# Layer step: cross-attention, retention, spatial gating, output projection and final norm

A Trainium2 kernel in Tile, and a series of changes to it. Each change is traced through the code, then its result is given.

The kernel runs one layer step over 544 tokens, kept feature-major in two halves of 272. Most projections use a seven-product scheme on 2×2 blocks: each `product` is 24 TensorE matmuls over hi/lo F32R pairs into a PSUM tile of tag `Y` or `X`, while `ahead` splits the next weight unit on ScalarE and VectorE. Raw weights arrive by DMA, most of them in three `raw` slots, and large SBUF blocks of successive phases share single slots by tag, as `mem[0]` and `mem[1]` do with `A["12"]` under `12h` and `12l`. Order comes from tracked data dependencies and slot releases, and `put` also keeps instructions in program order on their engine while `fixed[0]` is true. The tail squares and sums the result, spreads the row factors through PSUM, scales the sixteen blocks of each half and stores them.

## The inputs

The reference program's inputs, by name, type and shape:

~~~text
x_prompt: float32 [1, 512, 2048]
x_sample: float32 [1, 32, 2048]
mem_prompt: float32 [1, 256, 2048]
state_ret: float32 [1, 1, 8, 128, 128]
cache_mem_k: float32 [1, 1, 256, 4, 128]
cache_mem_v: float32 [1, 1, 256, 4, 128]
g_norm: float32 [1, 2048]
w_in: float32 [1, 2048, 6656]
g_ret: float32 [1, 1024]
g_gmlp: float32 [1, 512]
w_s: float32 [1, 4, 128, 128]
b_s: float32 [1, 4, 128]
g_mem: float32 [1, 2048]
w_mem_kv: float32 [1, 2048, 1024]
w_out: float32 [1, 2048, 2048]
g_final: float32 [2048]
~~~

## The kernel

This version passes the check below. Parts that the changes do not touch are left out, as marked.

~~~python
from contextlib import ExitStack
from itertools import chain, zip_longest
import concourse.bass as bass
import concourse.tile as tile
from concourse import mybir
from concourse._compat import with_exitstack
F32 = mybir.dt.float32
F32R = mybir.dt.float32r
AF = mybir.ActivationFunctionType
ALU = mybir.AluOpType
AX = mybir.AxisListType
P = 128
D = 2048
KT = 16
TP = 512
TS = 32
T = TP + TS
TH = T // 2
RH = 8
GG = 4
XH = 4
MEM = 256
EPS = 1e-6
DH = 128
KS = 8
GAMMA = [1.0 - 2.0 ** (-5.0 - h) for h in range(RH)]
C_RQ, C_RK, C_RV, C_RG = 0, 1024, 2048, 3072
C_GU, C_GV, C_GG, C_AQ, C_AG = 4096, 4608, 5120, 5632, 6144
PAIRS = ([(f"xa{h}", C_AQ + h * P, C_AG + h * P) for h in range(XH)]
# ... lines 30 to 32 left out
NO = 8
CAT = (["xa0", "xa1", "xa2", "xa3", "r4", "r5", "g0", "g2"] + ["r0", "r1", "r2", "r3", "r6", "r7", "g1", "g3"])
ORDER = [n for n, _, _ in PAIRS] + [f"o{i}" for i in range(NO)]
K_ID, K_TRI, K_KA, K_KD, K_KS, K_QD, K_QD2, K_COS, K_SIN, K_ALL = (
    0, 128, 256, 264, 272, 280, 288, 296, 840, 1384)
G_MEM, G_NORM, G_RET, G_FIN, G_ALL = 0, KT, 2 * KT, 2 * KT + RH, 3 * KT + RH
# ... lines 39 to 62 left out
def step_kernel(ctx: ExitStack, tc: tile.TileContext, a, o):
    nc = tc.nc
    fixed = [True]
    def put(instruction):
        if fixed[0]:
            tc.keep_in_program_order(instruction)
    def copy(out, in_, scale=1.0):
        put(nc.scalar.activation(out=out, in_=in_, func=AF.Copy, scale=scale))
    def tt(out, in0, in1, op):
        put(nc.vector.tensor_tensor(out=out, in0=in0, in1=in1, op=op))
    def stt(out, in0, scalar, in1, op0, op1):
        put(nc.vector.scalar_tensor_tensor(out=out, in0=in0, scalar=scalar, in1=in1, op0=op0, op1=op1))
    def matmul(out, lhsT, rhs, start, stop, **more):
        put(nc.tensor.matmul(out, lhsT=lhsT, rhs=rhs, start=start, stop=stop, **more))
    const = ctx.enter_context(tc.tile_pool(name="const", bufs=1))
    wp = ctx.enter_context(tc.tile_pool(name="wp", bufs=3))
    ap = ctx.enter_context(tc.tile_pool(name="ap", bufs=1))
    dp = ctx.enter_context(tc.tile_pool(name="dp", bufs=1, space=bass.MemoryType.DRAM))
    pmm = ctx.enter_context(tc.tile_pool(name="pmm", bufs=2, space=bass.MemoryType.PSUM))
    psm = ctx.enter_context(tc.tile_pool(name="psm", bufs=2, space=bass.MemoryType.PSUM))
    ct = const.tile([P, K_COS], F32, name="ct")
    gall = const.tile([P, G_ALL], F32, name="gall")
    gm, gn = gall[:, G_MEM:G_MEM + KT], gall[:, G_NORM:G_NORM + KT]
    gret, gfin = gall[:, G_RET:G_RET + RH], gall[:, G_FIN:G_FIN + KT]
    mhalf = const.tile([P, 8], F32, name="mhalf")
    ones = const.tile([P, P], F32, name="ones")
    ident = ct[:, K_ID:K_ID + P]
    tri = ct[:, K_TRI:K_TRI + P]
    cat = [dp.tile([P, 2, KS, TH], F32, name=f"cat{i}") for i in range(2)]
    cats = {b: dp.tile([P, KS, TH], F32, name=f"cat{b}") for b in ("S1", "S2", "S3", "S4")}
    def halves(x):
        return x.rearrange("p (g t) -> p g t", g=2)
    def keep(name, x):
        k = CAT.index(name)
        nc.sync.dma_start(out=cat[k // KS][:, :, k % KS], in_=halves(x))
    def acc(tag, name):
        return pmm.tile([P, 512], F32, tag=tag, name=name)
    def small(name):
        return psm.tile([P, 1024], F32, tag="sm", name=name)
    def tokens(t):
        return P if t < 4 else TS
    def token_tiles(t0, t1):
        return [(t, min(t + P, t1)) for t in range(t0, t1, P)]
    def rsqrt(out, in_, n):
        nc.gpsimd.tensor_tensor(out=out, in0=in_, in1=mhalf[0:n, 0:1].to_broadcast([n, in_.shape[1]]), op=ALU.pow)
    def split(hi, lo, src):
        copy(hi, src)
        tt(lo, src, hi.bitcast(F32), ALU.subtract)
    A = {}
    def new_block(b, name):
        at = "S3" if b == "21" else b
        if b == "S4":
            t = ap.tile([P, 2, KS, TH], F32R, tag="S4", name=f"{name}S4")
            A[b] = [t[:, 0], t[:, 1]]
        else:
            A[b] = [ap.tile([P, KS, TH], F32R, tag=f"{at}{u}", name=f"{name}{b}{u}") for u in "hl"]
        return A[b]
    def raw_weight(name):
        return wp.tile([P, KS, 2, P], F32, tag="raw", name=name, bufs=3)
    def unit(name, shape=None):
        shape = shape or [P, KS, P]
        return (wp.tile(shape, F32R, tag="whi", name=f"h_{name}", bufs=3), wp.tile(shape, F32R, tag="wlo", name=f"l_{name}", bufs=3))
    W = {}
    def load_half(i, half):
        if i < len(ORDER):
            w = W.setdefault(ORDER[i], {})
            if half not in w:
                if i + half == 0:
                    w[half] = ap.tile([P, KS, 2, P], F32, tag="S3h", name="wxa0_0")
                else:
                    w[half] = raw_weight(f"w{ORDER[i]}_{half}")
                nc.sync.dma_start(out=w[half].rearrange("p k b c -> p (k b c)"), in_=a["w"][i, half])
    def sources(name, key):
        w = W[name]
        r1, r2 = w[0], w[1]
        if key == "t2":
            tt(r1[:, :, 0, :], r1[:, :, 1, :], r1[:, :, 0, :], ALU.subtract)
            w["T2"] = wp.tile([P, KS, P], F32, tag="tmp", name=f"{name}T2", bufs=1)
            tt(w["T2"], r2[:, :, 1, :], r1[:, :, 0, :], ALU.subtract)
            return w["T2"]
        if key == "t1":
            tt(r2[:, :, 0, :], r2[:, :, 0, :], w["T2"], ALU.subtract)
            return r1[:, :, 0, :]
        if key == "t3":
            tt(r1[:, :, 1, :], r2[:, :, 1, :], r1[:, :, 1, :], ALU.subtract)
            return r1[:, :, 1, :]
        return {"11": r1[:, :, 0, :], "12": r1[:, :, 1, :], "21": r2[:, :, 0, :], "22": r2[:, :, 1, :],
                "t4": r2[:, :, 0, :]}[key]
    SEVEN = ("11", "21", "t2", "t1", "t3", "22", "t4")
    FOUR = {"xa0": (), "o0": ("11", "12", "21", "22"),
            f"o{NO - 1}": ("11", "21", "t2", "t1", "22", "t3", "t4")}
    units = [(n, key) for n in ORDER for key in FOUR.get(n, SEVEN)]
    begun, done = [], [0]
    def begin():
        if len(begun) < len(units):
            name, key = units[len(begun)]
            load_half(ORDER.index(name), 0)
            load_half(ORDER.index(name), 1)
            src = sources(name, key)
            u = unit(f"{name}{key}")
            copy(u[0], src)
            begun.append((src, u))
    def ahead():
        if done[0] < len(units):
            if done[0] == len(begun):
                begin()
            name, key = units[done[0]]
            src, u = begun[done[0]]
            tt(u[1], src, u[0].bitcast(F32), ALU.subtract)
            W[name][key] = u
            done[0] += 1
            begin()
    def multiply(ps, w, x, start, middle=None):
        for k in range(KS):
            if middle and k == 3:
                middle()
            for j, (ww, xx) in enumerate(((w[0], x[0]), (w[0], x[1]), (w[1], x[0]))):
                matmul(ps[:, 0:TH], lhsT=ww[:, k, :], rhs=xx[:, k, :], start=start and k == 0 and j == 0,
                                 stop=k == KS - 1 and j == 2, skip_group_check=True)
    def product(ps, name, key, b, start, middle=None):
        ahead()
        multiply(ps, W[name][key], A[b], start, middle)
    def part(name):
        return wp.tile([P, TH], F32, tag="part", name=name, bufs=3)
    def project(name, make, other=iter(()), drain=True):
        i = ORDER.index(name)
        load_half(i + 1, 0)
        x0 = make(f"{name}_0")
        y, x = acc("Y", f"{name}y"), acc("X", f"{name}x")
        product(y, name, "11", "11", True)
        u1 = part(f"{name}u1")
        copy(u1, y[:, 0:TH])
        next(other, None)
        product(x, name, "21", "12", True)
        tt(x0[:, 0:TH], u1, x[:, 0:TH], ALU.add)
        next(other, None)
        product(y, name, "t2", "S2", False)
        u2 = part(f"{name}u2")
        copy(u2, y[:, 0:TH])
        next(other, None)
        z = acc("X", f"{name}z")
        product(z, name, "t1", "S1", True)
        p5 = part(f"{name}p5")
        copy(p5, z[:, 0:TH])
        next(other, None)
        product(y, name, "t3", "S3", False)
        x1 = make(f"{name}_1")
        tt(x1[:, TH:T], p5, y[:, 0:TH], ALU.add)
        load_half(i + 1, 1)
        next(other, None)
        product(z, name, "22", "S4", False)
        tt(x1[:, 0:TH], u2, z[:, 0:TH], ALU.add)
        next(other, None)
        product(y, name, "t4", "22", False)
        copy(x0[:, TH:T], y[:, 0:TH])
        if drain:
            for _ in other:
                pass
        return x0, x1
    def together(*parts):
        for steps in zip_longest(*parts):
            yield
    def silu2(x, th):
        put(nc.scalar.activation(out=th, in_=x, func=AF.Tanh, scale=0.5))
        stt(x, th, 1.0, x, ALU.add, ALU.mult)
    def token_sums(ps, at, x, tiles, start, stop):
        for i, (t0, t1) in enumerate(tiles):
            matmul(ps[0:t1 - t0, at + i:at + i + 1], lhsT=x[:, t0:t1], rhs=ones[:, 0:1], start=start and i == 0, stop=stop,
                             skip_group_check=True)
    def token_factors(sums, name):
        n, m = sums.shape
        r = const.tile([P, 8], F32, tag="factors", name=name, bufs=2)
        put(nc.vector.tensor_scalar(out=r[0:n, 0:m], in0=sums, scalar1=1.0 / D, scalar2=EPS, op0=ALU.mult, op1=ALU.add))
        rsqrt(r[0:n, 0:m], r[0:n, 0:m], n)
        return r
    def diagonals(r, n, m, pool, name):
        d = pool.tile([n, m, n], F32, name=name)
        tt(d, ident[0:n, 0:n].unsqueeze(1).to_broadcast([n, m, n]), r[0:n, 0:m].unsqueeze(2).to_broadcast([n, m, n]),
           ALU.mult)
        return d
    def to_all_partitions(ps, d):
        n, m, _ = d.shape
        for i in range(0, m, 4):
            k = min(4, m - i)
            matmul(ps[:, i * n:(i + k) * n], lhsT=ones[0:n, :], rhs=d[0:n, i:i + k].rearrange("p i t -> p (i t)"),
                   start=True, stop=True)
# ... lines 249 to 254 left out
    def plain(name, end, between):
        ps = {}
        for j, (k, c, g) in enumerate(((0, 0, 0), (0, 1, 0), (0, 1, 1), (0, 0, 1), (1, 0, 0), (1, 1, 0), (1, 1, 1), (1, 0, 1))):
            if j % 2 == 0:
                ahead()
            if k == 0:
                ps[c, g] = acc("YX"[j % 2], f"{name}p{j}")
            multiply(ps[c, g], W[name][f"{k + 1}{c + 1}"], A[f"{g + 1}{k + 1}"], k == 0)
            if k == 1:
                end(c, g, ps[c, g])
            between(j)
    with tc.tile_pool(name="mkv", bufs=1, reuse_waits="tile") as mkv, ExitStack() as ctx_x:
        mkT_p = mkv.tile([P, XH, MEM], F32, name="mkT_p")
        mv_p = mkv.tile([P, 2, 512], F32, name="mv_p")
        pb = ctx_x.enter_context(tc.tile_pool(name="pb", bufs=1, reuse_waits="tile"))
        with tc.tile_pool(name="pa", bufs=1, reuse_waits="tile") as pa:
            mem = [ap.tile([P, KS, MEM], F32, tag=f"12{u}", name=f"mem{u}") for u in "hl"]
            mm = [[ap.tile([P, KS, MEM], F32R, tag=f"S{2 - i}{u}", name=f"mm{i}{u}") for u in "hl"] for i in range(2)]
            rm_bc = pa.tile([P, MEM], F32, name="rm_bc")
            r_bc = pa.tile([P, T], F32, name="r_bc")
            xk = [ap.tile([P, 2, KS, TH], F32, tag="S4", name="x0"), pb.tile([P, 2, KS, TH], F32, name="x1")]
            ssx = pa.tile([P, 6], F32, name="ssx")
            def load_mem(k0, k1):
                nc.sync.dma_start(out=mem[k0 // KS][:, k0 % KS:k0 % KS + k1 - k0], in_=a["mem"][:, k0:k1])
            def load_x(k0, k1):
                nc.sync.dma_start(out=xk[k0 // KS][:, :, k0 % KS:k0 % KS + k1 - k0], in_=a["xH"][:, :, k0:k1])
            def load_kv(which, q, pieces=1, tag=None):
                if tag:
                    r = ap.tile([P, 4, 512], F32, tag=tag, name=f"{which}{q}")
                else:
                    r = wp.tile([P, 4, 512], F32, tag="raw", name=f"{which}{q}", bufs=3)
                n = 4 // pieces
                for u in range(0, 4, n):
                    if which == "wk" and q == 0:
                        load_mem(u, u + n)
                    nc.sync.dma_start(out=r[:, u:u + n].rearrange("p k c -> p (k c)"),
                                      in_=a[which][q, :, u * 512:(u + n) * 512])
                return r
            def unit_kv(name, src):
                u = unit(name, [P, 2, 512])
                split(u[0], u[1], src)
                return u
            def halve(x, k):
                while k > 2:
                    k //= 2
                    tt(x[:, 0:k], x[:, 0:k], x[:, k:2 * k], ALU.add)
                s = part("sqm")[:, 0:MEM]
                tt(s, x[:, 0], x[:, 1], ALU.add)
                return s
            xt = {}
            def load_tokens(t):
                n = tokens(t)
                if t < 4:
                    xt[t] = ap.tile([P, D], F32, tag=("S3h", "S3l", "11h", "11l")[t], name=f"xt{t}")
                    nc.sync.dma_start(out=xt[t], in_=a["x"][t * P:t * P + n])
                else:
                    xt[t] = (wp.tile([TS, D // 2], F32, tag="tmp", name="xt4a", bufs=1),
                             const.tile([TS, D // 2], F32, tag="cs", name="xt4b"))
                    for i, x in enumerate(xt[t]):
                        nc.sync.dma_start(out=x, in_=a["x"][t * P:t * P + n, i * D // 2:(i + 1) * D // 2])
            def square_x(t):
                if t < 4:
                    put(nc.scalar.activation(out=xt[t], in_=xt[t], func=AF.Square, accum_out=ssx[:, t:t + 1]))
                else:
                    for i, x in enumerate(xt[t]):
                        put(nc.scalar.activation(out=x, in_=x, func=AF.Square, accum_out=ssx[0:TS, t + i:t + i + 1]))
                    tt(ssx[0:TS, t:t + 1], ssx[0:TS, t:t + 1], ssx[0:TS, t + 1:t + 2], ALU.add)
            def block(b, src):
                hi, lo = new_block(b, "A")
                for k in range(0, KS, 4):
                    u = slice(k, k + 4)
                    split(hi[:, u], lo[:, u], src[:, u])
            mem_tiles = token_tiles(0, MEM)
            wk = [load_kv("wk", 0, 2)]
            load_mem(4, 8)
# ... lines 330 to 352 left out
            def square_mem(u, n):
                i, ks = u // 4, slice(u % 4 * 2, u % 4 * 2 + 2 * n)
                put(nc.scalar.activation(out=mem[i][:, ks], in_=mem[i][:, ks], func=AF.Square))
# ... lines 356 to 373 left out
            def value_unit(v):
                if v < 8:
                    vu[v] = unit_kv(f"v{v}", wv[v // 2][:, v % 2 * 2:v % 2 * 2 + 2])
# ... lines 377 to 394 left out
            vps = small("vps")
            def value(v, part=None):
                for k in range(2 * v, 2 * v + 2) if part is None else (2 * v + part,):
                    for m in range(2):
                        for j, (mi, wi) in enumerate(((0, 0), (0, 1), (1, 0))):
                            matmul(vps[:, m * 512:(m + 1) * 512],
                                   lhsT=mm[k // KS][mi][:, k % KS, m * P:(m + 1) * P], rhs=vu[v][wi][:, k - 2 * v],
                                   start=(k == 0 and j == 0), stop=(k == KT - 1 and j == 2))
            def scale_x(i, k0, k1):
                for k in range(k0, k1):
                    stt(xk[i][:, :, k], xk[i][:, :, k], gn[:, KS * i + k:KS * i + k + 1], halves(r_bc), ALU.mult, ALU.mult)
            def split_x(i, k0, k1):
                if k0 == 0:
                    new_block(f"1{i + 1}", "A")
                h = A[f"1{i + 1}"]
                split(h[0][:, k0:k1], h[1][:, k0:k1], xk[i][:, 0, k0:k1])
# ... lines 411 to 425 left out
            to_all_partitions(ps, d)
            copy(r_bc, ps[:, 0:T])
            value(4, 1)
            square_mem(6, 2)
            scale_x(0, 0, 4)
            value_unit(6)
            for h in range(XH):
                copy(mkT_p[:, h], kps[h][:, 0:MEM])
            value(5)
            value_unit(7)
# ... lines 436 to 440 left out
            first = const.tile([P, 2, T], F32, tag="cs", name="Xxa0")
            pair = first[:, 0, :], first[:, 1, :]
            (h11, h21), (h12, h22) = ((x[:, 0], x[:, 1]) for x in xk)
            fps = {}
            def first_products(i, c, g):
                if i == 0:
                    fps[c, g] = acc("YX"[c], f"xa0p{c}{g}")
                for k in range(KS):
                    matmul(fps[c, g][:, 0:TH], lhsT=W["xa0"][i][:, k, c, :], rhs=xk[i][:, g, k],
                           start=i + k == 0, stop=i * k == KS - 1)
                if i:
                    copy(pair[c][:, g * TH:(g + 1) * TH], fps[c, g][:, 0:TH])
            load_half(1, 0)
            load_half(1, 1)
            first_products(0, 0, 1)
            scale_x(1, 0, 4)
            scale_x(1, 4, 8)
            first_products(0, 1, 1)
            block("22", h22)
            part1 = halve(mem[1], KS)
            first_products(0, 0, 0)
            split_x(1, 0, 4)
            split_x(1, 4, 8)
            ahead()
            first_products(0, 1, 0)
            tt(h11, h11, h21, ALU.subtract)
            ps = small("rm_ps")
            token_sums(ps, 512, part0, mem_tiles, True, False)
            token_sums(ps, 512, part1, mem_tiles, False, True)
            rm = token_factors(ps[:, 512:514], "rm")
            tt(h21, h21, h22, ALU.add)
            d = diagonals(rm, P, 2, pa, "rm_d")
            ahead()
            block("S1", h21)
            first_products(1, 0, 1)
            for m in range(2):
                copy(mv_p[:, m], vps[:, m * 512:(m + 1) * 512], scale=rm[:, m:m + 1])
            first_products(1, 1, 1)
            to_all_partitions(ps, d)
            copy(rm_bc, ps[:, 0:MEM])
            tt(h22, h22, h11, ALU.subtract)
            for h in range(XH):
                tt(mkT_p[:, h], mkT_p[:, h], rm_bc, ALU.mult)
            block("S2", h22)
            first_products(1, 0, 0)
            nc.sync.dma_start(out=o["cache_k"], in_=mkT_p)
            nc.sync.dma_start(out=o["cache_v"].rearrange("(m p) c -> p m c", p=P), in_=mv_p)
            first_products(1, 1, 0)
            def last_sums():
                block("S3", h11)
                yield
                tt(h12, h12, h22, ALU.subtract)
                yield
                block("S4", h12)
                put(nc.vector.tensor_scalar(out=gret, in0=gret, scalar1=0.5, scalar2=None, op0=ALU.mult))
                yield
            sums_left = last_sums()
        with tc.tile_pool(name="px", bufs=1, reuse_waits="tile") as px:
            def attend(h, aq, sg):
                hs = slice(h * P, (h + 1) * P)
                mkT_s = px.tile([P, MEM], F32, tag="mk", name=f"mk{h}")
                nc.sync.dma_start(out=mkT_s, in_=a["ck"][:, h])
                silu2(sg, px.tile([P, T], F32, tag="th", name=f"xth{h}"))
                yield
                pr = px.tile([P, 5, MEM], F32, tag="pr", name=f"pr{h}")
                st = px.tile([P, 3, 5], F32, tag="st", name=f"st{h}", bufs=2)
                for (t0, t1) in ((0, 4), (4, 5)):
                    n = tokens(t0)
                    ps = small(f"sc{h}_{t0}")
                    for t in range(t0, t1):
                        matmul(ps[0:n, (t - t0) * MEM:(t - t0 + 1) * MEM],
                                         lhsT=aq[:, t * P:t * P + n], rhs=mkT_p[:, h] if t < 4 else mkT_s, start=True, stop=True)
                    put(nc.vector.tensor_reduce(
                        out=st[0:n, 0, t0:t1],
                        in_=ps[0:n, 0:(t1 - t0) * MEM].rearrange("p (t m) -> p t m", m=MEM),
                        axis=AX.X, op=ALU.max, negate=True))
                    put(nc.vector.tensor_scalar(out=st[0:n, 0, t0:t1], in0=st[0:n, 0, t0:t1], scalar1=DH ** -0.5,
                                            scalar2=None, op0=ALU.mult))
# ... lines 519 to 529 left out
                mv_s = px.tile([P, 2, P], F32, tag="mk", name=f"mv{h}")
                nc.sync.dma_start(out=mv_s, in_=a["cv"][:, :, hs])
                pT = []
                for m in range(2):
# ... lines 534 to 537 left out
                    pT.append(px.tile([P, T], F32, tag=("pT", "th")[m], name=f"pT{h}{m}"))
# ... lines 539 to 548 left out
            for h in range(XH):
                other = chain(other, attend(h, *pair))
                if h + 1 < XH:
                    pair = project(f"xa{h + 1}", lambda name: px.tile([P, T], F32, tag="X", name=f"X{name}", bufs=3), other, False)
# ... lines 553 to 555 left out
    with tc.tile_pool(name="pr", bufs=1, reuse_waits="tile") as pr_:
        stats = [pr_.tile([P, 5, 8], F32, name=f"stats{i}") for i in range(2)]
        for s_ in stats:
            nc.vector.memset(s_, 1.0)
        def tmp(name):
            return pr_.tile([P, 5, P], F32, tag="tmp", name=name, bufs=3)
        def flat(t):
            return t.rearrange("p t e -> p (t e)")[:, 0:T]
        cs = const.tile([P, 2, T], F32, tag="cs", name="cs")
        nc.scalar.dma_start(out=cs, in_=a["table"][:, K_COS:].rearrange("p (u t) -> p u t", u=2))
        cos, sin = cs[:, 0, :], cs[:, 1, :]
        def rope(x, name):
            sw = flat(tmp(f"sw_{name}"))
            copy(sw[0:64], x[64:128])
            copy(sw[64:128], x[0:64])
            tt(x, x, cos, ALU.mult)
            tt(sw, sw, sin, ALU.mult)
            tt(x, x, sw, ALU.add)
        first_k = pr_.tile([P, 5, P], F32, tag="kn", name="kN0")
        first_v = pr_.tile([P, 5, P], F32, tag="v", name="vN0", bufs=2)
        kept = {}
        def scores(h, q, k):
# ... lines 578 to 596 left out
            kN = pr_.tile([P, 5, P], F32, tag="kn", name=f"kN{h}") if h else first_k
# ... lines 598 to 600 left out
        def retain(h, x, sg):
# ... lines 602 to 609 left out
            v = pr_.tile([P, 5, P], F32, tag="v", name=f"vN{h}", bufs=2) if h else first_v
# ... lines 611 to 617 left out
            S = pr_.tile([P, 6, P], F32, tag="S", name=f"S{h}")
            nc.sync.dma_start(out=S[:, 4, :], in_=a["state_ret"][h])
            copy(S[:, 0, :], pu[:, 0:P])
            for t in range(1, 4):
                stt(S[:, t, :], S[:, t - 1, :], gam ** P, pu[:, t * P:(t + 1) * P], ALU.mult, ALU.add)
            stt(S[:, 5, :], S[:, 4, :], gam ** TS, pu[:, 512:640], ALU.mult, ALU.add)
            nc.sync.dma_start(out=o["state_p"][h], in_=S[:, 3, :])
            nc.sync.dma_start(out=o["state_s"][h], in_=S[:, 5, :])
            yield
            yield
            po = small(f"po{h}")
            for t in range(5):
                n = tokens(t)
                nc.tensor.matmul(po[0:n, t * P:(t + 1) * P], lhsT=sT[0:n, t * P:t * P + n], rhs=v[0:n, t, :],
                                 start=True, stop=(t == 0))
                if t > 0:
                    nc.tensor.matmul(po[0:n, t * P:(t + 1) * P], lhsT=q[:, t * P:t * P + n],
                                     rhs=S[:, t - 1 if t < 4 else 4, :], start=False, stop=True)
            s_ = stats[h % 2]
            bn = pr_.tile([P, 5, 6], F32, tag="bn", name=f"bn{h}", bufs=2)
            for t in range(5):
                n = tokens(t)
                nc.vector.bn_stats(out=bn[0:n, t, :], in_=po[0:n, t * P:(t + 1) * P])
                nc.vector.bn_aggr(out=s_[0:n, t, 0:2], in_=bn[0:n, t, :])
            nc.vector.tensor_scalar(out=s_[:, :, 2], in0=s_[:, :, 1], scalar1=ct[:, K_QD2 + h:K_QD2 + h + 1],
                                    scalar2=EPS, op0=ALU.mult, op1=ALU.add)
            rsqrt(s_[:, :, 3], s_[:, :, 2], P)
            yield
            nc.vector.tensor_scalar(out=s_[:, :, 4], in0=s_[:, :, 3], scalar1=ct[:, K_QD + h:K_QD + h + 1],
                                    scalar2=None, op0=ALU.mult)
            on = tmp(f"on{h}")
            for t in range(5):
                n = tokens(t)
                nc.vector.tensor_scalar(out=on[0:n, t, :], in0=po[0:n, t * P:(t + 1) * P], scalar1=s_[0:n, t, 0:1],
                                        scalar2=s_[0:n, t, 4:5], op0=ALU.subtract, op1=ALU.mult)
            yield
            pt = small(f"pt{h}")
            for t in range(5):
                n = tokens(t)
                nc.tensor.transpose(pt[:, t * P:t * P + n], on[0:n, t, :], ident[0:n, 0:n])
            stt(sg, pt[:, 0:T], gret[:, h:h + 1], sg, ALU.mult, ALU.mult)
            keep(f"r{h}", sg)
        def make_vg(name):
            return pr_.tile([P, T], F32, tag="vg", name=f"X{name}", bufs=3)
        other = iter(())
        for h in range(RH):
            q, k = project(f"qk{h}", lambda name: pr_.tile([P, T], F32, tag="qk", name=f"X{name}", bufs=4), other, False)
            x, sg = project(f"vg{h}", make_vg, chain(other, scores(h, q, k)))
            other = retain(h, x, sg)
        gv0 = const.tile([P, 2, T], F32, tag="cs", name="Xgv0")
        gvT = list(project("gv0", lambda name: gv0[:, int(name[-1]), :], other, False))
    with tc.tile_pool(name="pg", bufs=1, reuse_waits="tile") as pg:
        gg_bc = pg.tile([P, 512], F32, name="gg_bc")
        bs_bc = pg.tile([P, 512], F32, name="bs_bc")
        wsT = pg.tile([P, GG, P], F32, name="wsT")
        nc.sync.dma_start(out=wsT, in_=a["wsT"])
        nc.scalar.dma_start(out=gg_bc, in_=a["g_gmlp"].to_broadcast([P, 512]))
        nc.scalar.dma_start(out=bs_bc, in_=a["b_s"].to_broadcast([P, 512]))
        def make(name):
            return pg.tile([P, T], F32, tag="X", name=f"X{name}", bufs=5)
        def cat_sums(k):
            c = pg.tile([P, 2, 2, TH], F32, tag="c", name=f"cats{k}", bufs=2)
            for i in range(2):
                nc.sync.dma_start(out=c[:, i], in_=cat[i][:, :, k])
            b11, b21, b12, b22 = (c[:, i, g] for i in range(2) for g in range(2))
            sums(b11, b21, b12, b22, (b22, b11, b21, b12))
            for b, x in zip(("S1", "S2", "S3", "S4"), (b22, b11, b21, b12)):
                nc.sync.dma_start(out=cats[b][:, k], in_=x)
        def sums(b11, b21, b12, b22, out):
            s1, s2, s3, s4 = out
            tt(s1, b21, b22, ALU.add)
            tt(s3, b11, b21, ALU.subtract)
            tt(s2, s1, b11, ALU.subtract)
            tt(s4, b12, s2, ALU.subtract)
        def in_turn(*steps):
            for step in steps:
                for f in step:
                    f()
                yield
        gvT += project("gv1", make, together(other, in_turn((), (lambda: cat_sums(0),), (), (lambda: cat_sums(1),))))
        gvN = pg.tile([P, 5, 512], F32, name="gvN")
        tt(wsT, wsT, tri.unsqueeze(1).to_broadcast([P, GG, P]), ALU.mult)
        def rows_of_v():
            stats = {}
            for t in range(6):
                if t < 5:
# ... lines 704 to 707 left out
                    bn = pg.tile([P, 12], F32, tag="bn", name=f"gbn{t}", bufs=2)
# ... lines 709 to 722 left out
        def load_block(b):
            hi, lo = new_block(b, "C")
            src = cats[b] if b in cats else cat[int(b[1]) - 1][:, int(b[0]) - 1]
            nc.sync.dma_start(out=lo[:, 0:K7].bitcast(F32), in_=src[:, 0:K7])
        def split_block(b):
            hi, lo = A[b]
            for u in (slice(0, 4), slice(4, K7)):
                split(hi[:, u], lo[:, u], lo[:, u].bitcast(F32))
        def split_last(b, x):
            split(A[b][0][:, K7], A[b][1][:, K7], x)
        def load(b):
            return lambda: load_block(b)
        def cut(b):
            return lambda: split_block(b)
        def total(k):
            return lambda: cat_sums(k)
        gates = {}
        def gate_steps(g, gu, gate):
            silu2(gate, pg.tile([P, T], F32, tag="th", name=f"gth{g}"))
# ... lines 742 to 747 left out
            s = pg.tile([P, T], F32, tag="s", name=f"s{g}")
# ... lines 749 to 772 left out
        zfirst = const.tile([P, 2, 2, TH], F32, tag="cs", name="z0")
        x7 = {f"{g + 1}{i + 1}": gates[2 + i][:, g * TH:(g + 1) * TH] for i in range(2) for g in range(2)}
        nc.sync.dma_start(out=zfirst, in_=a["xH"][:, :, 0:2])
        s7 = pg.tile([P, 4, TH], F32, tag="c", name="s7", bufs=2)
        def between(j):
# ... lines 778 to 787 left out
            elif j == 3:
                split_block("S2")
                split_last("S2", s7[:, 1])
            elif j == 4:
                load_half(ORDER.index("o1"), 1)
            elif j == 5:
                split_block("S1")
                split_last("S1", s7[:, 0])
            elif j == 6:
                split_block("S3")
                split_last("S3", s7[:, 2])
        def end(c, g, ps):
            z = zfirst[:, g, c]
            tt(z, ps[:, 0:TH], z, ALU.add)
# ... lines 802 to 804 left out
        z0 = dp.tile([P, 2, 2, TH], F32, name="z0d")
        nc.sync.dma_start(out=z0, in_=zfirst)
    with tc.tile_pool(name="po", bufs=1, reuse_waits="tile") as po_:
        zT = po_.tile([P, 2, KT, TH], F32, name="zT")
        ss = const.tile([P, 2, T], F32, tag="cs", name="ss")
        def squares(fp, g, cols=(0, 1)):
            ts = slice(g * TH, (g + 1) * TH)
            for c in cols:
                z = zT[:, g, 2 * fp + c]
                if fp == 0:
                    put(nc.scalar.activation(out=ss[:, c, ts], in_=z, func=AF.Square))
                else:
                    s = part(f"sq{fp}{c}{g}")
                    put(nc.scalar.activation(out=s, in_=z, func=AF.Square))
                    tt(ss[:, c, ts], ss[:, c, ts], s, ALU.add)
                copy(z, z, scale=gfin[:, 2 * fp + c:2 * fp + c + 1])
        TQ = TH // 4
        class Finish:
            def __init__(self, g):
                self.g, self.tiles = g, [(t, t + TQ) for t in range(g * TH, (g + 1) * TH, TQ)]
            def sum(self, x, start, stop):
                if start:
                    self.ps = small(f"fin{self.g}")
                token_sums(self.ps, 600, x, self.tiles, start, stop)
            def factors(self, meanwhile=lambda: None):
                r = token_factors(self.ps[0:TQ, 600:604], f"rf{self.g}")
                meanwhile()
                self.d = diagonals(r, TQ, 4, po_, f"df{self.g}")
            def spread(self):
                to_all_partitions(self.ps, self.d)
            def rows(self, k0, k1):
                z = zT[:, self.g, k0:k1]
                tt(z, z, self.ps[:, 0:TH].unsqueeze(1).to_broadcast([P, k1 - k0, TH]), ALU.mult)
                nc.sync.dma_start(out=o["y"][:, self.g, k0:k1], in_=z)
        def last_square(c, g):
            s = po_.tile([P, T], F32, tag="last", name=f"last{c}{g}", bufs=1)
            z = zT[:, g, 2 * NO - 2 + c]
            tt(s[:, g * TH:(g + 1) * TH], z, z, ALU.mult)
            copy(z, z, scale=gfin[:, 2 * NO - 2 + c:2 * NO - 1 + c])
            return s
        def join(g):
            ts = slice(g * TH, (g + 1) * TH)
            tt(ss[:, 0, ts], ss[:, 0, ts], ss[:, 1, ts], ALU.add)
        nc.sync.dma_start(out=zT[:, :, 0:2], in_=z0)
        for fp in range(1, NO):
            name = f"o{fp}"
            i = ORDER.index(name)
            load_half(i + 1, 0)
            ks = slice(2 * fp, 2 * fp + 2)
            nc.sync.dma_start(out=zT[:, :, ks], in_=a["xH"][:, :, ks])
            def add(c, g, ps):
                z = zT[:, g, 2 * fp + c]
                tt(z, ps[:, 0:TH], z, ALU.add)
            y, x = acc("Y", f"{name}y"), acc("X", f"{name}x")
            product(y, name, "11", "11", True)
            add(0, 0, y)
            product(x, name, "21", "12", True)
            add(0, 0, x)
            if fp == 1:
                squares(0, 0)
                squares(0, 1)
            product(y, name, "t2", "S2", False)
            add(1, 0, y)
            x = acc("X", f"{name}z")
            product(x, name, "t1", "S1", True)
            add(1, 1, x)
            if fp < NO - 1:
                product(y, name, "t3", "S3", False)
                add(1, 1, y)
                load_half(i + 1, 1)
                product(x, name, "22", "S4", False)
                add(1, 0, x)
                product(y, name, "t4", "22", False)
                add(0, 1, y)
                squares(fp, 0)
                squares(fp, 1)
            else:
                fixed[0] = True
                f0, f1 = Finish(0), Finish(1)
                squares(fp, 0, (0,))
                join(0)
                product(x, name, "22", "S4", False)
                add(1, 0, x)
                s = last_square(1, 0)
                def sums0():
                    f0.sum(ss[:, 0], True, False)
                    f0.sum(s, False, True)
                product(y, name, "t3", "S3", False, sums0)
                f0.factors()
                add(1, 1, y)
                squares(fp, 1, (1,))
                join(1)
                product(y, name, "t4", "22", False, f0.spread)
                f0.rows(0, 4)
                f0.rows(4, 8)
                f1.sum(ss[:, 0], True, False)
                add(0, 1, y)
                s = last_square(0, 1)
                f1.sum(s, False, True)
                f1.factors(lambda: f0.rows(8, 12))
                f0.rows(12, 16)
                for _ in range(9):
                    matmul(x[:, 0:P], lhsT=ones, rhs=ones, start=True, stop=True)
                f1.spread()
                for k0, k1 in ((0, 4), (4, 8), (8, 12), (12, 14), (14, 15), (15, 16)):
                    f1.rows(k0, k1)
_OUTS = [("y", (P, 2, KT, TH)), ("state_p", (RH, P, P)), ("cache_k", (P, XH, MEM)), ("cache_v", (MEM, 512)),
         ("state_s", (RH, P, P)), ("state_v", (TS, 512))]
def laid_out(i):
    import numpy as np
    def feature_major(x):
        return np.ascontiguousarray(x.T.reshape(KT, P, x.shape[0]).transpose(1, 0, 2))
    def weight(w, c0, c1):
        w = np.stack([w[:, c0:c0 + P], w[:, c1:c1 + P]], 1)
        return w.reshape(2, KS, P, 2 * P).transpose(0, 2, 1, 3).reshape(2, P, KS * 2 * P)
    r = {"table": constant_table()}
    w_in, w_out, w_kv = i["w_in"][0], i["w_out"][0], i["w_mem_kv"][0]
    w_out = w_out.reshape(KT, P, D)[[{"r": 0, "g": 8, "x": 12}[n[0]] + int(n[-1]) for n in CAT]].reshape(D, D)
    r["w"] = np.stack([weight(w_in, c0, c1) for _, c0, c1 in PAIRS]
                      + [weight(w_out, 256 * f, 256 * f + P) for f in range(NO)])
    for n, c0 in (("wk", 0), ("wv", 512)):
        r[n] = np.ascontiguousarray(w_kv[:, c0:c0 + 512].reshape(4, 4, P, 512).transpose(0, 2, 1, 3)).reshape(4, P, 2048)
    r["mem"] = feature_major(i["mem_prompt"][0])
    r["x"] = np.concatenate([i["x_prompt"][0], i["x_sample"][0]], 0)
    r["xH"] = np.ascontiguousarray(feature_major(r["x"]).reshape(P, KT, 2, TH).transpose(0, 2, 1, 3))
    r["ck"] = np.ascontiguousarray(i["cache_mem_k"][0, 0].transpose(2, 1, 0))
    r["cv"] = np.ascontiguousarray(i["cache_mem_v"][0, 0].reshape(2, P, 512).transpose(1, 0, 2))
    r["state_ret"] = np.ascontiguousarray(i["state_ret"][0, 0])
    r["wsT"] = np.ascontiguousarray(i["w_s"][0].transpose(2, 0, 1))
    r["b_s"] = np.ascontiguousarray(i["b_s"][0].reshape(1, 512))
    r["g_gmlp"] = np.ascontiguousarray(i["g_gmlp"][0].reshape(1, 512))
    r["gains"] = np.ascontiguousarray(np.concatenate(
        [g.reshape(-1, P) for g in (i["g_mem"][0], i["g_norm"][0], i["g_ret"][0], i["g_final"])], 0).T)
    return r
def kernel(**inputs):
# ... lines 940 to 944 left out
    for name, v in laid_out({k: np.asarray(v) for k, v in inputs.items()}).items():
        arrays[f"in_{name}"] = v
        a[name] = nc.dram_tensor(f"in_{name}", v.shape, mybir.dt.from_np(v.dtype), kind="ExternalInput").ap()
    for name, shape in _OUTS:
        o[name] = nc.dram_tensor(f"out_{name}", shape, F32, kind="ExternalOutput").ap()
# ... lines 950 to 958 left out
~~~

## The check

Each version is built for the chip and then run in the instruction-level simulator with its race detector on. The run must end, and the outputs must be finite and agree with the reference within bounds. A version can fail by a data race (a PSUM bank conflict among them), a semaphore race, a deadlock, NaN or inf, wrong values, a read of memory that it has not written, or a refusal by the build. The simulator fills memory that was never written with NaN and refuses most reads of bytes that still belong to an earlier tile. Tile gives a tile its slot at its first write; tiles of one tag take their slots in the order in which the code first writes them, while other ready work may be reordered; a deadlock over slots is found when the kernel is built.

## Change 1, to the kernel above

~~~diff
--- before.py
+++ after.py
@@ -295,12 +295,10 @@
                 split(u[0], u[1], src)
                 return u
             def halve(x, k):
-                while k > 2:
+                while k > 1:
                     k //= 2
                     tt(x[:, 0:k], x[:, 0:k], x[:, k:2 * k], ALU.add)
-                s = part("sqm")[:, 0:MEM]
-                tt(s, x[:, 0], x[:, 1], ALU.add)
-                return s
+                return x[:, 0]
             xt = {}
             def load_tokens(t):
                 n = tokens(t)
@@ -470,8 +468,6 @@
             rm = token_factors(ps[:, 512:514], "rm")
             tt(h21, h21, h22, ALU.add)
             d = diagonals(rm, P, 2, pa, "rm_d")
-            ahead()
-            block("S1", h21)
             first_products(1, 0, 1)
             for m in range(2):
                 copy(mv_p[:, m], vps[:, m * 512:(m + 1) * 512], scale=rm[:, m:m + 1])
@@ -479,10 +475,12 @@
             to_all_partitions(ps, d)
             copy(rm_bc, ps[:, 0:MEM])
             tt(h22, h22, h11, ALU.subtract)
+            block("S2", h22)
+            ahead()
+            first_products(1, 0, 0)
+            block("S1", h21)
             for h in range(XH):
                 tt(mkT_p[:, h], mkT_p[:, h], rm_bc, ALU.mult)
-            block("S2", h22)
-            first_products(1, 0, 0)
             nc.sync.dma_start(out=o["cache_k"], in_=mkT_p)
             nc.sync.dma_start(out=o["cache_v"].rearrange("(m p) c -> p m c", p=P), in_=mv_p)
             first_products(1, 1, 0)
@@ -812,10 +810,10 @@
             for c in cols:
                 z = zT[:, g, 2 * fp + c]
                 if fp == 0:
-                    put(nc.scalar.activation(out=ss[:, c, ts], in_=z, func=AF.Square))
+                    nc.scalar.activation(out=ss[:, c, ts], in_=z, func=AF.Square)
                 else:
                     s = part(f"sq{fp}{c}{g}")
-                    put(nc.scalar.activation(out=s, in_=z, func=AF.Square))
+                    nc.scalar.activation(out=s, in_=z, func=AF.Square)
                     tt(ss[:, c, ts], ss[:, c, ts], s, ALU.add)
                 copy(z, z, scale=gfin[:, 2 * fp + c:2 * fp + c + 1])
         TQ = TH // 4
@@ -826,9 +824,8 @@
                 if start:
                     self.ps = small(f"fin{self.g}")
                 token_sums(self.ps, 600, x, self.tiles, start, stop)
-            def factors(self, meanwhile=lambda: None):
+            def factors(self):
                 r = token_factors(self.ps[0:TQ, 600:604], f"rf{self.g}")
-                meanwhile()
                 self.d = diagonals(r, TQ, 4, po_, f"df{self.g}")
             def spread(self):
                 to_all_partitions(self.ps, self.d)
@@ -879,7 +876,6 @@
                 squares(fp, 0)
                 squares(fp, 1)
             else:
-                fixed[0] = True
                 f0, f1 = Finish(0), Finish(1)
                 squares(fp, 0, (0,))
                 join(0)
@@ -901,13 +897,12 @@
                 add(0, 1, y)
                 s = last_square(0, 1)
                 f1.sum(s, False, True)
-                f1.factors(lambda: f0.rows(8, 12))
+                f0.rows(8, 12)
+                f1.factors()
                 f0.rows(12, 16)
-                for _ in range(9):
-                    matmul(x[:, 0:P], lhsT=ones, rhs=ones, start=True, stop=True)
                 f1.spread()
-                for k0, k1 in ((0, 4), (4, 8), (8, 12), (12, 14), (14, 15), (15, 16)):
-                    f1.rows(k0, k1)
+                for k in (0, 2, 4, 8, 12):
+                    f1.rows(k, k + (2 if k < 4 else 4))
 _OUTS = [("y", (P, 2, KT, TH)), ("state_p", (RH, P, P)), ("cache_k", (P, XH, MEM)), ("cache_v", (MEM, 512)),
          ("state_s", (RH, P, P)), ("state_v", (TS, 512))]
 def laid_out(i):
~~~

The change makes `halve` sum in place and return `x[:, 0]`, moves `ahead()`, `block("S1", h21)` and `block("S2", h22)`, and drops `fixed[0] = True`, some `put` calls and the nine filler matmuls from the tail. Two things are to be checked: whether `split_x` can obtain the `12h`/`12l` slots while `token_sums` still has `part0` and `part1` to read, and whether the unpinned tail keeps each `start=True` matmul first.

`halve` now returns `x[:, 0]`, so `part1` is a view of `mem[1]`, as `part0`, made in lines left out, is of `mem[0]`. The single `12h` and `12l` slots (`bufs=1`) therefore stay held until TensorE runs `token_sums`, and the first writes of `A["12"]`, a ScalarE `copy` and a VectorE `tt` in `split_x(1, 0, 4)`, wait for that. On VectorE `halve(mem[1], KS)` stands ahead of that `tt`. On TensorE `first_products(0, 0, 0)` and `first_products(0, 1, 0)` come first, reading `xk[0]` and `W["xa0"][0]`; `rm_ps` fits beside `vps` in two `sm` slots. Nothing that `token_sums` needs lies behind `split_x`, so the slots fall free.

In the tail the two `f0.sum` calls issue eight matmuls to columns 600 to 603, and only the first starts. They share the tile's second bank, where accesses are serialised in program order. The 24 matmuls of a `product` all write the same 272 columns, so they stay ordered too. `to_all_partitions` starts in the first bank; by the Trainium skill's page "PSUM — Partial Sum Buffer" that clears written bits there alone.

Verdict: it passes the check.

Result: the version passed the check.

## Change 2, on top of change 1

~~~diff
--- before.py
+++ after.py
@@ -295,10 +295,12 @@
                 split(u[0], u[1], src)
                 return u
             def halve(x, k):
-                while k > 1:
+                while k > 2:
                     k //= 2
                     tt(x[:, 0:k], x[:, 0:k], x[:, k:2 * k], ALU.add)
-                return x[:, 0]
+                s = part("sqm")[:, 0:MEM]
+                tt(s, x[:, 0], x[:, 1], ALU.add)
+                return s
             xt = {}
             def load_tokens(t):
                 n = tokens(t)
@@ -454,12 +456,12 @@
             scale_x(1, 0, 4)
             scale_x(1, 4, 8)
             first_products(0, 1, 1)
-            block("22", h22)
-            part1 = halve(mem[1], KS)
-            first_products(0, 0, 0)
             split_x(1, 0, 4)
             split_x(1, 4, 8)
+            block("22", h22)
+            first_products(0, 0, 0)
             ahead()
+            part1 = halve(mem[1], KS)
             first_products(0, 1, 0)
             tt(h11, h11, h21, ALU.subtract)
             ps = small("rm_ps")
~~~

The change puts the final sum of `halve` back into a `part` tile and reorders `split_x(1, ...)`, `block("22", h22)`, `ahead()` and `halve(mem[1], KS)` among the first products. Two things are to be checked: whether the last access to `mem[1]` comes before the first write of `A["12"]` into its slots, and whether `h12` and `h22` are split after `scale_x` and before their in-place subtractions.

`mem[1]` is `meml` under tag `12l`, and `A["12"][1]` is `A12l` under the same tag; `ap` has `bufs=1`, so one slot serves both. `split_x(1, 0, 4)` now stands before `block("22", h22)`, and `part1 = halve(mem[1], KS)` stands after `ahead()`. The first write of `A12l` is the subtract in `split`; the last accesses of `meml` are the three sums of `halve`. All are `tt` on VectorE, and `put` keeps them in program order.

The subtract waits for the slot, the slot waits for the three sums, and the sums stand behind the subtract. The stall spreads: `token_sums` needs `part1`, and `first_products(1, 0, 1)`, a reader of `W["xa0"][1]`, follows it on TensorE. The `xa1` units need VectorE as well. So that half and both `xa1` halves keep the three `raw` slots, and the load of `xa2` gets none.

At the second place `scale_x(1, 4, 8)` precedes both splits, and the subtractions into `h22` and `h12` follow them. That order holds, but the circle stops the build.

Verdict: it deadlocks.

Result: the version deadlocked.

~~~text
DeadlockException: Deadlock detected!
Tile A12l_626 (needed by I-628, InstTensorTensor from kernel.py::72) is waiting for a slot of tag '12l' of pool 'ap' (bufs=1); all of that tag's slots are held by meml_109.
Tile wxa2_0_748 (needed by I-749, InstDMACopy from kernel.py::134) is waiting for a slot of tag 'raw' of pool 'wp' (bufs=3); all of that tag's slots are held by wxa0_1_159, wxa1_0_595, wxa1_1_597.
If the tiles on a line above must be live at the same time, raise bufs= for their tag or give some of them another tag.
  line 947, in kernel: with tile.TileContext(nc) as tc:
~~~

## Change 3, to the kernel above

~~~diff
--- before.py
+++ after.py
@@ -172,16 +172,16 @@
             W[name][key] = u
             done[0] += 1
             begin()
-    def multiply(ps, w, x, start, middle=None):
+    def multiply(ps, w, x, start, middle=None, at=3):
         for k in range(KS):
-            if middle and k == 3:
+            if middle and k == at:
                 middle()
             for j, (ww, xx) in enumerate(((w[0], x[0]), (w[0], x[1]), (w[1], x[0]))):
                 matmul(ps[:, 0:TH], lhsT=ww[:, k, :], rhs=xx[:, k, :], start=start and k == 0 and j == 0,
                                  stop=k == KS - 1 and j == 2, skip_group_check=True)
-    def product(ps, name, key, b, start, middle=None):
+    def product(ps, name, key, b, start, middle=None, at=3):
         ahead()
-        multiply(ps, W[name][key], A[b], start, middle)
+        multiply(ps, W[name][key], A[b], start, middle, at)
     def part(name):
         return wp.tile([P, TH], F32, tag="part", name=name, bufs=3)
     def project(name, make, other=iter(()), drain=True):
@@ -832,6 +832,13 @@
                 self.d = diagonals(r, TQ, 4, po_, f"df{self.g}")
             def spread(self):
                 to_all_partitions(self.ps, self.d)
+                self.aside = part(f"rr{self.g}")
+                copy(self.aside, self.ps[:, 0:TH])
+            def rows_aside(self, k0, k1):
+                z = zT[:, self.g, k0:k1]
+                put(nc.gpsimd.tensor_tensor(out=z, in0=z, in1=self.aside.unsqueeze(1).to_broadcast([P, k1 - k0, TH]),
+                                            op=ALU.mult))
+                nc.sync.dma_start(out=o["y"][:, self.g, k0:k1], in_=z)
             def rows(self, k0, k1):
                 z = zT[:, self.g, k0:k1]
                 tt(z, z, self.ps[:, 0:TH].unsqueeze(1).to_broadcast([P, k1 - k0, TH]), ALU.mult)
@@ -901,13 +908,12 @@
                 add(0, 1, y)
                 s = last_square(0, 1)
                 f1.sum(s, False, True)
-                f1.factors(lambda: f0.rows(8, 12))
+                f0.rows(8, 12)
+                f1.factors()
                 f0.rows(12, 16)
-                for _ in range(9):
-                    matmul(x[:, 0:P], lhsT=ones, rhs=ones, start=True, stop=True)
                 f1.spread()
-                for k0, k1 in ((0, 4), (4, 8), (8, 12), (12, 14), (14, 15), (15, 16)):
-                    f1.rows(k0, k1)
+                for k in (0, 2, 4, 8, 12):
+                    f1.rows(k, k + (2 if k < 4 else 4))
 _OUTS = [("y", (P, 2, KT, TH)), ("state_p", (RH, P, P)), ("cache_k", (P, XH, MEM)), ("cache_v", (MEM, 512)),
          ("state_s", (RH, P, P)), ("state_v", (TS, 512))]
 def laid_out(i):
~~~

The change lets `multiply` and `product` take the position of `middle`, has `spread` copy the row factors into a `part` tile, defines `rows_aside`, and reorders and recuts the closing `rows` calls. Two things are to be checked: whether `rr0` and `rr1` obtain `part` slots alongside the tiles of `squares`, and whether the new `f1.rows` ranges cover all sixteen blocks exactly once.

Tag `part` has three slots, and a slot falls free when its tile's readers are done. Near the end its tiles are first written in the order `sq611`, `sq700`, `sq711`, `rr0`, `rr1`. Each `sq` tile is read by the `tt` into `ss` that follows it in `squares`, and those three adds stand before `f0.spread`. The `copy` into `rr0` waits for `to_all_partitions`, whose one matmul over 4 × 68 columns fills the 272 it reads. `rr0` takes one slot and `rr1` another that an `sq` tile has left, so neither waits for a tile still in use.

For `f1` the loop gives starts 0, 2, 4, 8, 12 with widths 2, 2, 4, 4, 4: sixteen blocks, each once. `f0` keeps four ranges of four. Block 15 of group 1 is final after `squares(fp, 1, (1,))`, and block 14 after `last_square(0, 1)`, both ahead of `f1.spread`. The default `at=3` keeps every insertion point, and the dropped matmuls wrote `x[:, 0:P]` only after `add(1, 0, x)` had read it.

Verdict: it passes the check.

Result: the version passed the check.

## Change 4, on top of change 3

~~~diff
--- before.py
+++ after.py
@@ -826,9 +826,8 @@
                 if start:
                     self.ps = small(f"fin{self.g}")
                 token_sums(self.ps, 600, x, self.tiles, start, stop)
-            def factors(self, meanwhile=lambda: None):
+            def factors(self):
                 r = token_factors(self.ps[0:TQ, 600:604], f"rf{self.g}")
-                meanwhile()
                 self.d = diagonals(r, TQ, 4, po_, f"df{self.g}")
             def spread(self):
                 to_all_partitions(self.ps, self.d)
@@ -901,19 +900,23 @@
                 add(1, 1, y)
                 squares(fp, 1, (1,))
                 join(1)
-                product(y, name, "t4", "22", False, f0.spread)
+                product(y, name, "t4", "22", False, f0.spread, 1)
                 f0.rows(0, 4)
                 f0.rows(4, 8)
+                f0.rows_aside(8, 12)
+                f0.rows_aside(12, 16)
                 f1.sum(ss[:, 0], True, False)
                 add(0, 1, y)
                 s = last_square(0, 1)
                 f1.sum(s, False, True)
-                f0.rows(8, 12)
                 f1.factors()
-                f0.rows(12, 16)
+                for _ in range(9):
+                    matmul(x[:, 0:P], lhsT=ones, rhs=ones, start=True, stop=True)
                 f1.spread()
-                for k in (0, 2, 4, 8, 12):
-                    f1.rows(k, k + (2 if k < 4 else 4))
+                f1.rows_aside(12, 14)
+                f1.rows_aside(14, 16)
+                for k0, k1 in ((0, 4), (4, 8), (8, 10), (10, 12)):
+                    f1.rows(k0, k1)
 _OUTS = [("y", (P, 2, KT, TH)), ("state_p", (RH, P, P)), ("cache_k", (P, XH, MEM)), ("cache_v", (MEM, 512)),
          ("state_s", (RH, P, P)), ("state_v", (TS, 512))]
 def laid_out(i):
~~~

The change calls `f0.spread` at `k == 1`, moves some final row scalings to GpSimd through `rows_aside`, and restores the nine filler matmuls before `f1.spread`. Two things are to be checked: whether each `aside` is filled before `rows_aside` reads it and keeps its `part` slot until then, and whether every block of `zT` is scaled and stored exactly once per group, after its last `add` and `copy`.

`spread` fills `ps[:, 0:TH]` with 4 × 68 columns on TensorE, then ScalarE copies them into `aside`; `rows_aside` reads that tile, so the tracked dependency holds GpSimd until the copy is done. The Trainium skill's page "PSUM — Partial Sum Buffer" bars GpSimd from PSUM, and `aside` and `zT` are both in SBUF. Tag `part` has three slots. `sq700` and `sq711` are read by adds that stand before `f0.spread`, so a slot is left for `rr1` while `rr0` stays held for its two GpSimd reads. At `k == 1` the spread needs `f0.d`; VectorE makes it ahead of `add(1, 1, y)`, which the `t4` matmuls into `y` await anyway.

Group 0 is scaled as 0–4, 4–8 by `rows` and 8–12, 12–16 by `rows_aside`; group 1 as 12–14, 14–16 aside and 0–4, 4–8, 8–10, 10–12. Each makes sixteen blocks without overlap. Group 0 ends its updates with `last_square(1, 0)`, group 1 with `last_square(0, 1)`, and both precede their scalings. The nine matmuls overwrite `x` after `add(1, 0, x)`.

Verdict: it passes the check.

Result: the version passed the check.

## Change 5, on top of change 1

~~~diff
--- before.py
+++ after.py
@@ -295,10 +295,12 @@
                 split(u[0], u[1], src)
                 return u
             def halve(x, k):
-                while k > 1:
+                while k > 2:
                     k //= 2
                     tt(x[:, 0:k], x[:, 0:k], x[:, k:2 * k], ALU.add)
-                return x[:, 0]
+                s = part("sqm")[:, 0:MEM]
+                tt(s, x[:, 0], x[:, 1], ALU.add)
+                return s
             xt = {}
             def load_tokens(t):
                 n = tokens(t)
~~~

The change makes `halve` stop at two blocks and write the last sum into a `part` tile named `sqm`, which it returns in place of `x[:, 0]`. Two things are to be checked: whether every access to `mem[0]` and `mem[1]` precedes the first write of `A["12"]` in `split_x`, and whether `part0` and `part1` keep their `part` slots until `token_sums` has read them.

`square_mem(6, 2)` squares blocks 4 to 7 of `mem[1]` on ScalarE early on. `halve(mem[1], KS)` then adds four blocks, adds two, and writes the sum of the last two into `sqm`: three `tt` on VectorE. It stands after `block("22", h22)`; `first_products(0, 0, 0)` and `split_x(1, 0, 4)` follow. `put` keeps the `tt` instructions in program order, so the subtract that first writes `A12l` comes after the last access of `meml`. `part0` is the `sqm` tile of `mem[0]`, summed before this stretch in lines left out, so `token_sums`, which stands after `split_x`, reads neither `mem` tile. Both `12h` and `12l` are free when `split_x` asks for them.

Tag `part` has three slots, of which `part0` and `part1` hold two, and a slot passes on only after its tile's readers finish. Between `halve(mem[1], KS)` and `token_sums` the writes go to `A["12"]`, the weight units, `h11` and PSUM. `token_sums` reads columns 0–127 and 128–255 of each tile, and `u1` in `project("xa1")` is requested later. Both sums are intact when TensorE reads them.

Verdict: it passes the check.

Result: the version passed the check.

## Change 6, to the kernel above

~~~diff
--- before.py
+++ after.py
@@ -647,9 +647,8 @@
                                     scalar2=None, op0=ALU.mult)
             on = tmp(f"on{h}")
             for t in range(5):
-                n = tokens(t)
-                nc.vector.tensor_scalar(out=on[0:n, t, :], in0=po[0:n, t * P:(t + 1) * P], scalar1=s_[0:n, t, 0:1],
-                                        scalar2=s_[0:n, t, 4:5], op0=ALU.subtract, op1=ALU.mult)
+                nc.vector.tensor_scalar(out=on[:, t, :], in0=po[:, t * P:(t + 1) * P], scalar1=s_[:, t, 0:1],
+                                        scalar2=s_[:, t, 4:5], op0=ALU.subtract, op1=ALU.mult)
             yield
             pt = small(f"pt{h}")
             for t in range(5):
~~~

The change drops `n = tokens(t)` from the normalising loop in `retain`, so that each `tensor_scalar` runs on all 128 partitions, the 32-token tile at `t == 4` included. Two things are to be checked: whether `po[:, 512:640]` is written on every partition that is now read, and whether all rows of `s_[:, 4, 0:1]` and `s_[:, 4, 4:5]` hold written values.

`po` is `small(f"po{h}")`, 1024 columns on 128 partitions, in one of the two `sm` slots that earlier tiles have used. For `t` from 0 to 3 `tokens(t)` is 128, and the matmuls fill every partition of their columns. At `t == 4` it is 32, so both matmuls write `po[0:32, 512:640]`. The new `tensor_scalar` reads `po[:, 512:640]`, which takes in partitions 32 to 127: 96 × 128 words that this tile never received. They hold what former tiles of the tag left, such as a `sc{h}_0` of `attend` with its 4 × 256 columns on 128 partitions. The simulator refuses that read, and it meets it first in `po0`, at `h == 0`.

`stats` is set to 1.0 over all of `[P, 5, 8]`; `bn_aggr` rewrites columns 0 and 1 of rows 0 to 31 at `t == 4`, and columns 2 to 4 are computed on all partitions. Both scalars are therefore written everywhere.

The extra rows would not reach an output, because the transposes read `on[0:n, t, :]`. The simulator refuses the read all the same.

Verdict: it reads memory that it has not written, or goes out of bounds.

Result: the version read memory that it had not written, or went out of bounds.

~~~text
RuntimeError: Attempt to read data for psum tensor po0_2317 (id: 55) accessed memory that's potentially conflicting with
  - sc2_0_1388 (line 101, id: 31)
  - pT_ps3_1_1634 (line 101, id: 40)
~~~
